# A change to a kernel

A Trainium2 kernel in Tile for eight cores. Each change is traced through the code before it is run; then its result is given, and at the end why.

## The inputs

From the reference program:

~~~python
D_MODEL = 1024
BATCH = 1
SEQ = 256
DEPTH = 2
GRID_W = 64
CTX_LEN = 256
HEAD_DIM = 64
HA = 4
DA = HEAD_DIM
HB = 8
KVB = 2
GB = HB // KVB
DH = HEAD_DIM
WINDOW = 128
BLOCK = 128
ROPE_BASE = 10000.0
N_EXPERTS = 16
N_GROUPS = 4
EXPERTS_PER_GROUP = N_EXPERTS // N_GROUPS
TOP_K = 2
D_EXPERT = 512
MOE_CHUNK = 128
EPS = 1e-6
NEG = -1e30
D_QA = HA * 2 * DA
D_VA = HA * 2 * DA
D_QB = HB * DH
D_KB = KVB * DH
D_IN = 2 * D_QA + D_VA + D_QB + 2 * D_KB
D_MIX_OUT = HA * 2 * DA + HB * DH
SPLITS = (D_QA, 2 * D_QA, 2 * D_QA + D_VA, 2 * D_QA + D_VA + D_QB, 2 * D_QA + D_VA + D_QB + D_KB)
kernel_name = "hybrid_diffattn_swa_moe_dit_block"
_drawn_inputs = setup_float32
def setup_float32(seed: int = 0) -> dict:
    key = jax.random.key(0)
    ks = jax.random.split(key, 20)
    def nrm(k, shape, s):
        return jax.random.normal(k, shape, jnp.float32) * s
    return {
        "x": nrm(ks[0], (BATCH, SEQ, D_MODEL), 1.0),
        "c": nrm(ks[1], (BATCH, D_MODEL), 1.0),
        "ctx": nrm(ks[2], (BATCH, CTX_LEN, D_MODEL), 1.0),
        "c_ctx": nrm(ks[3], (D_MODEL,), 1.0),
        "w_ada": nrm(ks[4], (DEPTH, D_MODEL, 6 * D_MODEL), 0.5 * D_MODEL ** -0.5),
        "b_ada": nrm(ks[5], (DEPTH, 6 * D_MODEL), 0.02),
        "norm_attn": 1.0 + nrm(ks[6], (DEPTH, D_MODEL), 0.05),
        "norm_ffn": 1.0 + nrm(ks[7], (DEPTH, D_MODEL), 0.05),
        "w_in": nrm(ks[8], (DEPTH, D_MODEL, D_IN), D_MODEL ** -0.5),
        "w_out": nrm(ks[9], (DEPTH, D_MIX_OUT, D_MODEL), D_MIX_OUT ** -0.5),
        "lambda_qk": nrm(ks[10], (DEPTH, 4, DA), 0.1),
        "subln": 1.0 + nrm(ks[11], (DEPTH, 2 * DA), 0.05),
        "sink": nrm(ks[12], (DEPTH, HB), 0.5),
        "w_router": nrm(ks[13], (D_MODEL, N_EXPERTS), D_MODEL ** -0.5),
        "b_router": nrm(ks[14], (N_EXPERTS,), 0.01),
        "w1": nrm(ks[15], (DEPTH, N_EXPERTS, D_MODEL, D_EXPERT), D_MODEL ** -0.5),
        "w3": nrm(ks[16], (DEPTH, N_EXPERTS, D_MODEL, D_EXPERT), D_MODEL ** -0.5),
        "w2": nrm(ks[17], (DEPTH, N_EXPERTS, D_EXPERT, D_MODEL), D_EXPERT ** -0.5),
        "norm_final": 1.0 + nrm(ks[18], (D_MODEL,), 0.05),
    }
def setup_float32(seed=0):
    import zlib
    import numpy as np
    out = dict(_drawn_inputs(seed))
    spreads = {}
    factors = {'lambda_qk': 3.661, 'sink': 24.006, 'subln': 2.9}
    for name, (base, spread) in spreads.items():
        noise = np.random.default_rng([zlib.crc32(name.encode()), seed]).standard_normal(out[name].shape)
        drawn = base * np.exp(spread * noise) if base else spread * noise
        out[name] = __import__('jax').numpy.asarray(drawn.astype(out[name].dtype))
    for name, factor in factors.items():
        out[name] = (out[name] * factor).astype(out[name].dtype)
    return out
def setup_inputs():
    return {k: jnp.asarray(v).astype(jnp.bfloat16) for k, v in setup_float32(0).items()}
~~~

## The kernel

This version passes the check below. Parts that the changes do not touch are left out, as marked.

~~~python
import math
import ml_dtypes
import numpy as np
import concourse.bass as bass
from concourse import mybir
ACT = mybir.ActivationFunctionType
ALU = mybir.AluOpType
AX = mybir.AxisListType
F32 = mybir.dt.float32
BF = mybir.dt.bfloat16
I32 = mybir.dt.int32
U32 = mybir.dt.uint32
GROUPS = [list(range(8))]
AXES = ("core_a", "core_b", "hbm")
EPS = 1e-6
NEG = -1e30
CAP = 128
# ... lines 18 to 28 left out
def _consts():
    p = np.arange(128)
    ident = np.eye(128, dtype=np.float32)
# ... lines 32 to 38 left out
    ones = np.ones((128, 128), np.float32)
    tau = np.arange(256)
    tok = 32 * ((tau % 128) // 16) + 16 * (tau // 128) + tau % 16
    mask = np.zeros((128, 2, 256), np.float32)
# ... lines 43 to 46 left out
    pos = np.where(((d % 64) // 32 == 0)[:, None], (tok // 64)[None, :], (tok % 64)[None, :]).astype(np.float32)
    ang = pos * inv[d % 16][:, None]
    cos, sin = np.cos(ang), np.sin(ang)
    sel = (p[:, None] % 16 == np.arange(16)[None, :]).astype(np.float32)
    iota = np.broadcast_to(np.arange(1, 129, dtype=np.float32), (128, 128))
    parts = dict(ident=ident, rot=rot, utri=utri, ones=ones, mask=mask.reshape(128, 512), cos=cos, sin=sin, sel=sel, iota=iota)
    off, cols = {}, 0
# ... lines 54 to 57 left out
def kernel(tc, ins, outs):
# ... lines 59 to 69 left out
    with es:
        cp = es.enter_context(tc.sbuf_pool(name="const", bufs=1))
        wp = es.enter_context(tc.sbuf_pool(name="weights", bufs=1))
        sb = es.enter_context(tc.sbuf_pool(name="work", bufs=1))
        wk = es.enter_context(tc.sbuf_pool(name="work2", bufs=2))
        ps = es.enter_context(tc.psum_pool(name="psum", bufs=1))
        def mm_ps(name):
            return ps.tile([128, 512], F32, tag="mm", bufs=5, name=name)
        def tr_ps(name):
            return ps.tile([128, 1024], BF, tag="tr", bufs=2, name=name)
        def sm_ps(name):
            return ps.tile([128, 128], F32, tag="sm", bufs=1, name=name)
        def gather(dst, dst_ap, src_ap, pattern, rearrange=False, **sizes):
            with tc.collective(replica_groups=GROUPS, shared_outs=[dst[:]], sems=1) as cc:
                (recv,) = cc.sems
                kw = dict(rearrange=pattern) if rearrange else dict(repeat=pattern)
                inc = cc.remote_dma_broadcast_einops(dst_ap, src_ap, remote_sem=recv, sizes=sizes or None, **kw)
                cc.wait_inc(recv, inc, acquire=[dst[:]])
        cTr = cp.tile([128, 2, 8], BF, name="cTr")
        sp.dma_start(out=cTr[:, 0, :], in_=ins["c"][0].rearrange("(p k) -> p k", p=128))
# ... lines 90 to 97 stand in the diff
                    ld.ins, after.ins.name, mybir.DependencyInfo(mybir.DependencyClass.Sync, mybir.DependencyReason.DATA),
                    reason="bulk load paced behind exchanges",
                )
        pieces = []
        def pump(n, after=None):
            for _ in range(min(n, len(pieces))):
                gated(pieces.pop(0)(), after)
        def load_ada(l):
            w = ins["w_ada"][l].rearrange("(p k) c -> p k c", k=8)
            def one(h):
                if l == 1 and h == 0:
                    wada.append(wp.tile([128, 8, 768], BF, tag="wada", bufs=1, name="wada1"))
                return sp.dma_start(out=wada[l][:, 2 * h:2 * h + 2, :], in_=w[:, 2 * h:2 * h + 2, :])
            for h in range(4):
                pieces.append(lambda h=h: one(h))
        load_ada(0)
        pump(4)
        xrow = sb.tile([64, 1024], BF, name="xrow")
        sp.dma_start(out=xrow[0:32, :], in_=ins["x"][0])
        sp.dma_start(out=xrow[32:64, :], in_=ins["ctx"][0])
        vrow = cp.tile([56, 128], BF, name="vrow")
# ... lines 119 to 133 left out
        brt = cp.tile([64, 16], BF, name="brt")
        pool.dma_start(out=brt[:], in_=ins["b_router"].partition_broadcast(64))
        rct = cp.tile([128, 32], F32, name="rct")
# ... lines 137 to 139 left out
        def cs(k):
            a, b = coff[k]
            return cst[:, a:b]
        ident, rot, utri, ones = cs("ident"), cs("rot"), cs("utri"), cs("ones")
        mask = cs("mask").rearrange("p (i k) -> p i k", i=2)
        pid = sp.partition_id()
        win, wout, wexp = [], [], []
        for l in range(2):
            win.append(wp.tile([128, 8, 448], BF, name=f"win{l}"))
# ... lines 149 to 159 left out
        def load_wout(l):
            w = ins["w_out"][l].rearrange("(k p) c -> p k c", p=128)
            wout.append(None)
            def one(h):
                if h == 0:
                    wout[l] = wp.tile([128, 8, 1024], BF, tag="wout", bufs=1, name=f"wout{l}")
                return sp.dma_start(out=wout[l][:, 2 * h:2 * h + 2, :], in_=w[:, 2 * h:2 * h + 2, :])
            for h in range(4):
                pieces.append(lambda h=h: one(h))
        def load_exp(l):
            d = {}
            wexp.append(d)
            def one(k, e, h):
                n = 4 if k == "w2" else 8
                if h == 0:
                    d[k, e] = wp.tile([128, n, 4096 // n], BF, tag="wexp", bufs=8, name=f"{k}_{l}_{e}")
                s = slice(h * n // 2, (h + 1) * n // 2)
                return sp.dma_start(out=d[k, e][:, s, :], in_=ins[k][l, e].rearrange("(k p) f -> p k f", p=128)[:, s, :])
            for k, e in (("w1", 0), ("w3", 0), ("w1", 1), ("w3", 1), ("w2", 0), ("w2", 1)):
                for h in range(2):
                    pieces.append(lambda k=k, e=e, h=h: one(k, e, h))
        load_win(0)
        pump(6)
        load_wout(0)
        load_exp(0)
        load_ada(1)
        load_win(1)
        load_wout(1)
        load_exp(1)
        t_ = tr_ps("vT_ps")
        pe.transpose(t_[:, 0:56], vrow[:], ident[0:56, 0:56])
# ... lines 191 to 201 stand in the diff
            pe.transpose(t_[:, k * 64:(k + 1) * 64], xrow[:, k * 128:(k + 1) * 128], ident[0:64, 0:64])
        dve.tensor_copy(xT[:].rearrange("p k r -> p (k r)"), t_[:, 0:512])
        wr = cp.tile([128, 8, 16], F32, name="wr")
# ... lines 205 to 210 stand in the diff
        dve.tensor_reduce(ls[:], lp[:].rearrange("p l j d -> p (l j) d"), AX.X, ALU.add)
        le = cp.tile([64, 4], F32, name="le")
        act.activation(le[:], ls[:], ACT.Exp)
        neglam, sublnT = [], []
        for l in range(2):
            lam_init = 0.8 - 0.6 * math.exp(-0.3 * l)
            t = cp.tile([64, 1], F32, name=f"neglam{l}")
            dve.scalar_tensor_tensor(out=t[:], in0=le[:, 2 * l + 1:2 * l + 2], scalar=-lam_init, in1=le[:, 2 * l:2 * l + 1], op0=ALU.add, op1=ALU.subtract)
            neglam.append(t)
            t = cp.tile([128, 1], F32, name=f"sublnT{l}")
# ... lines 221 to 227 stand in the diff
                    pe.matmul(p_[:, 2 * i:2 * i + 2], lhsT=wada[l][:, k, i * 128:(i + 1) * 128], rhs=cS[:, k, :], start=k == 0, stop=k == 7)
            own = sb.tile([128, 6, 2], F32, name=f"mod_own{l}")
            dve.tensor_tensor(
# ... lines 231 to 236 stand in the diff
            modv.append(v)
            for lst, c6, base in ((Aa, 1, 0), (Af, 4, 16)):
                t = sb.tile([128, 8, 2], F32, name=f"A{c6}_{l}")
# ... lines 240 to 298 stand in the diff
            t1 = wk.tile([128, 2, 256], F32, tag="f1", name="rope1")
            t2 = wk.tile([128, 2, 256], F32, tag="f2", name="rope2")
# ... lines 301 to 486 stand in the diff
            Sw = wk.tile([128, 4, 2, CAP], BF, tag="Sw", bufs=1, name="Sw")
            for t in range(ntl):
                for e in range(2):
                    j = 2 * t + e
# ... lines 491 to 533 stand in the diff
                        pe.matmul(p_[:], lhsT=u[:, f, :], rhs=W["w2", e][:, f, 512 * n:512 * n + 512], start=f == 0, stop=f == 3)
                    if n:
# ... lines 536 to 541 stand in the diff
                    for e in range(2):
                        pe.matmul(p_[:], lhsT=SwT[:, e, t, :], rhs=ysel[:, e, 512 * n:512 * n + 512], start=e == 0, stop=e == 1)
                    o = ysend[:, t, 512 * n:512 * n + 512]
                    if n:
# ... lines 546 to 569 stand in the diff
        for t in range(2):
            (sp if t else act).dma_start(out=ov[:, t], in_=fall[:, t, :])
~~~

## The check

Each version is built for the chip and then run in the instruction-level simulator with its race detector on. The run must end, and the outputs must be finite and agree with the reference within bounds. A version can fail by a data race, a semaphore race, a deadlock, NaN or inf, wrong values, a read of memory that it has not written, or a refusal by the build. The simulator fills memory that was never written with NaN and refuses most reads of bytes that still belong to an earlier tile. Tile gives a tile its slot at its first write; tiles of one tag take their slots in the order in which the code first writes them, while other ready work may be reordered; a deadlock over slots is found when the kernel is built. The race detector takes semaphore waits and drains, with what follows from them, as order. Queue order serves between TensorE's matmuls and transposes, except in the row-tile case below; on another engine it does not order a compute instruction's write after an earlier compute instruction's read, whatever the distance. It also counts as data races, when nothing orders them, two engines on one PSUM bank and 32-partition quadrant, reads included; two matmuls from different row tiles of one tiling mode into one bank and quadrant; and two Pool instructions in which different Q7 cores both read or both write the same 16 partitions, the cores being counted from each operand's start partition. A wait on an engine's compute instruction covers its earlier compute instructions. Most reads of SBUF or PSUM bytes last written under another tensor's name are refused, padding included.

## Change 1, to the kernel above

~~~diff
--- before.py
+++ after.py
@@ -90,8 +90,11 @@
         sp.dma_start(out=cTr[:, 1, :], in_=ins["c_ctx"].rearrange("(p k) -> p k", p=128))
         wada = []
         wada.append(wp.tile([128, 8, 768], BF, tag="wada", bufs=1, name="wada0"))
+        def actset(i):
+            act.add_instruction(mybir.InstLoadActFuncSet(act_func_set_id=i, name=nc.get_next_instruction_name(), engine=act.engine))
+        actset(6)
         epsb = cp.tile([128, 1], F32, name="epsb")
-        pool.memset(epsb[:], EPS)
+        dve.memset(epsb[:], EPS)
         def gated(ld, after):
             if after is not None:
                 tc.add_manual_dep(
@@ -191,11 +194,11 @@
         vT = cp.tile([128, 56], F32, name="vT")
         dve.tensor_copy(vT[:], t_[:, 0:56])
         cth = cp.tile([128, 2, 8], F32, name="cth")
-        act.activation(cth[:], cTr[:], ACT.Tanh, scale=0.5)
-        c1 = cp.tile([128, 2, 8], F32, name="c1")
-        dve.scalar_tensor_tensor(out=c1[:], in0=cth[:], scalar=1.0, in1=cTr[:], op0=ALU.add, op1=ALU.mult)
+        act.activation(cth[:], cTr[:], ACT.Exp, scale=-1.0)
+        dve.tensor_scalar(cth[:], cth[:], 1.0, None, ALU.add)
+        dve.reciprocal(cth[:], cth[:])
         cS = cp.tile([128, 8, 2], BF, name="cS")
-        dve.tensor_scalar(cS[:].rearrange("p k g -> p g k"), c1[:], 0.5, None, ALU.mult)
+        dve.tensor_tensor(cS[:].rearrange("p k g -> p g k"), cth[:], cTr[:], ALU.mult)
         xT = sb.tile([128, 8, 64], F32, name="xT")
         t_ = tr_ps("xT_ps")
         for k in range(8):
@@ -205,6 +208,8 @@
         pool.tensor_copy(wr[:], wrb[:])
         snf = cp.tile([128, 2], F32, name="snf")
         pool.tensor_copy(snf[:], snk[:])
+        brf = cp.tile([64, 16], F32, name="brf")
+        dve.scalar_tensor_tensor(out=brf[:], in0=rct[0:64, 0:16], scalar=-(2.0 ** -22), in1=brt[:], op0=ALU.mult, op1=ALU.add)
         lp = cp.tile([64, 2, 2, 64], F32, name="lp")
         dve.tensor_tensor(lp[:], lamr[:, :, 0::2, :], lamr[:, :, 1::2, :], ALU.mult)
         ls = cp.tile([64, 4], F32, name="ls")
@@ -221,7 +226,7 @@
             dve.tensor_scalar(t[:], vT[:, 52 + l:53 + l], 1.0 - lam_init, None, ALU.mult)
             sublnT.append(t)
         modv, Aa, Af = [], [], []
-        def ada(l):
+        def ada_mm(l):
             p_ = sm_ps(f"ada_ps{l}")
             for i in range(6):
                 for k in range(8):
@@ -231,6 +236,8 @@
                 own[:], p_[:, 0:12].rearrange("p (i g) -> p i g", g=2),
                 vT[:, 40 + 6 * l:46 + 6 * l].unsqueeze(2).to_broadcast([128, 6, 2]), ALU.add,
             )
+            return own
+        def ada_gather(l, own):
             full = sb.tile([128, 96], F32, name=f"mod{l}")
             gather(full, full[:].rearrange("p (r f) -> p r f", r=8), own[:].rearrange("p i g -> p (i g)"), "R p f -> S p R f")
             v = full[:].rearrange("p (c k g) -> p c k g", c=6, k=8)
@@ -240,59 +247,88 @@
                 g = vT[:, base + 8 * l:base + 8 * l + 8].unsqueeze(2).to_broadcast([128, 8, 2])
                 dve.scalar_tensor_tensor(out=t[:], in0=v[:, c6], scalar=1.0, in1=g, op0=ALU.add, op1=ALU.mult)
                 lst.append(t)
-        def rsqrt(dst, src_ps, n, scale, tagp):
-            n_ = src_ps.shape[0]
-            act.activation(dst, src_ps, ACT.Ln, scale=scale, bias=epsb[0:n_])
+        def rsqrt(dst, src_ps, scale):
+            act.activation(dst, src_ps, ACT.Ln, scale=scale, bias=epsb[0:src_ps.shape[0]])
             act.activation(dst, dst, ACT.Exp, scale=-0.5)
-        def xhat(nt):
-            xs = xT[:, :, 0:nt]
+        def ga(ap):
+            return ap.rearrange("p k (g a) -> p k g a", a=32)
+        def gb(v, ks, gs):
+            n, g = ks.stop - ks.start, gs.stop - gs.start
+            return v[:, ks, gs].unsqueeze(3).to_broadcast([128, n, g, 32])
+        def regions(nt, by_k):
+            if by_k or nt == 32:
+                return [(slice(4 * i, 4 * i + 4), slice(0, nt // 32)) for i in range(2)]
+            return [(slice(0, 8), slice(g, g + 1)) for g in range(2)]
+        def residual(parts, ys, gate, A, norm_ps, rows_ps=None):
+            tmp = wk.tile([128, 8, 64], F32, tag="tmp", bufs=1, name="tmp")
+            xA = wk.tile([128, 8, 64], F32, tag="xA", bufs=1, name="xA")
             sq = wk.tile([128, 8, 64], BF, tag="sq", name="sq")
-            act.activation(sq[:, :, 0:nt], xs, ACT.Square)
-            p_ = sm_ps("ss_ps")
+            for (ks, gs), y in zip(parts, ys):
+                s = slice(32 * gs.start, 32 * gs.stop)
+                if y is not None:
+                    dve.tensor_tensor(ga(tmp[:, ks, s]), ga(y), gb(gate, ks, gs), ALU.mult)
+                    dve.tensor_tensor(xT[:, ks, s], xT[:, ks, s], tmp[:, ks, s], ALU.add)
+                act.activation(sq[:, ks, s], xT[:, ks, s], ACT.Square)
+            for (ks, gs) in parts:
+                s = slice(32 * gs.start, 32 * gs.stop)
+                for k in range(ks.start, ks.stop):
+                    pe.matmul(norm_ps[:, s], lhsT=ones, rhs=sq[:, k, s], start=k == 0, stop=k == 7)
+            if rows_ps is not None:
+                n = 32 * parts[-1][1].stop
+                for k in range(8):
+                    pe.matmul(rows_ps[0:n], lhsT=sq[:, k, 0:n], rhs=ones[:, 0:1], start=k == 0, stop=k == 7)
+            for (ks, gs) in parts:
+                s = slice(32 * gs.start, 32 * gs.stop)
+                dve.tensor_tensor(ga(xA[:, ks, s]), ga(xT[:, ks, s]), gb(A, ks, gs), ALU.mult)
+            return xA
+        def warm(rhs, n):
+            w_ps = mm_ps("warm_ps")
+            for _ in range(n):
+                pe.matmul(w_ps[:, 0:rhs.shape[-1]], lhsT=ident, rhs=rhs, start=True, stop=True)
+        def shift_rows(l, nt):
+            B = modv[l][:, 3]
+            bx = wk.tile([128, 8, 64], F32, tag="xA", bufs=1, name="bx")
+            pool.tensor_copy(ga(bx[:, :, 0:nt]), gb(B, slice(0, 8), slice(0, nt // 32)))
+            p_ = sm_ps("bw_ps")
             for k in range(8):
-                pe.matmul(p_[:, 0:nt], lhsT=ones, rhs=sq[:, k, 0:nt], start=k == 0, stop=k == 7)
-            rs = wk.tile([128, 64], F32, tag="rs", name="rs")
-            rsqrt(rs[:, 0:nt], p_[:, 0:nt], nt, 1.0 / 1024, "nr")
-            xn = wk.tile([128, 8, 64], F32, tag="xn", bufs=1, name="xn")
-            dve.tensor_tensor(xn[:, :, 0:nt], xs, rs[:, 0:nt].unsqueeze(1).to_broadcast([128, 8, nt]), ALU.mult)
-            return xn
-        def modulate(xn, A, B, nt):
-            h = wk.tile([128, 8, 64], BF, tag="h", name="h")
-            for g in range(nt // 32):
-                s = slice(32 * g, 32 * g + 32)
-                a = A[:, :, g].unsqueeze(2).to_broadcast([128, 8, 32])
-                b = B[:, :, g].unsqueeze(2).to_broadcast([128, 8, 32])
-                dve.tensor_tensor(xn[:, :, s], xn[:, :, s], a, ALU.mult)
-                dve.tensor_tensor(h[:, :, s], xn[:, :, s], b, ALU.add)
-            return h
-        def add_gated(y_ps, gate, nt):
-            y = y_ps[:].rearrange("p (k r) -> p k r", k=8)
-            tmp = wk.tile([128, 8, 64], F32, tag="tmp", bufs=1, name="tmp")
-            for g in range(nt // 32):
-                s = slice(32 * g, 32 * g + 32)
-                b = gate[:, :, g].unsqueeze(2).to_broadcast([128, 8, 32])
-                dve.tensor_tensor(tmp[:, :, s], y[:, :, s], b, ALU.mult)
-                dve.tensor_tensor(xT[:, :, s], xT[:, :, s], tmp[:, :, s], ALU.add)
+                pe.matmul(p_[0:nt, 0:16], lhsT=bx[:, k, 0:nt], rhs=wr[:, k, :], start=k == 0, stop=k == 7)
+            bw = sb.tile([64, 16], F32, tag="Lbw", name=f"bw{l}")
+            dve.tensor_copy(bw[0:nt], p_[0:nt, 0:16])
+            bb = wk.tile([128, 8, 64], BF, tag="bb", bufs=1, name="bb")
+            pool.tensor_copy(bb[:, :, 0:nt], bx[:, :, 0:nt])
+            r_ps = tr_ps("br_ps")
+            for k in range(8):
+                pe.transpose(r_ps[0:nt, 128 * k:128 * k + 128], bb[:, k, 0:nt], ident)
+            brow = sb.tile([64, 1024], BF, tag="Lbrow", name=f"brow{l}")
+            act.copy(brow[0:nt, :], r_ps[0:nt, :])
+            return brow, bw
         def attention(l, h):
             nq = 4 if l == 0 else 2
             hT = sb.tile([128, 8, 512], BF, tag="hT", name=f"hT{l}")
             gather(hT, hT[:], h[:].rearrange("p k r -> p (k r)"), "R p f -> S p R f")
+            shifted = shift_rows(l, 16 * nq)
+            warm(h[:].rearrange("p k r -> p (k r)"), 8)
             hv = hT[:].rearrange("p r (k t a) -> p r k t a", k=8, t=4)
             qk = sb.tile([128, 2, 512], BF, tag="Lqk", name=f"qk{l}")
+            def proj(p_, c0, n, nt):
+                for k in range(8):
+                    pe.matmul(
+                        p_[0:n, 0:128 * nt].rearrange("p (t r a) -> p t r a", t=nt, r=8), lhsT=win[l][:, k, c0:c0 + n],
+                        rhs=hv[:, :, k, 0:nt, :].rearrange("p r t a -> p t r a"), start=k == 0, stop=k == 7,
+                    )
             for m in range(2):
                 nt = nq if m == 0 else 4
                 p_ = mm_ps(f"qk_ps{m}")
-                for k in range(8):
-                    pe.matmul(
-                        p_[:, 0:128 * nt].rearrange("p (t r a) -> p t r a", t=nt, r=8), lhsT=win[l][:, k, 128 * m:128 * m + 128],
-                        rhs=hv[:, :, k, 0:nt, :].rearrange("p r t a -> p t r a"), start=k == 0, stop=k == 7,
-                    )
+                proj(p_, 128 * m, 128, nt)
                 if m == 0:
                     ev = act.activation(qk[:, 0, 0:128 * nt], p_[:, 0:128 * nt], ACT.Copy, scale=0.125)
                     pump(2 if l == 0 else 1, ev)
                 else:
                     dve.tensor_copy(qk[:, 1, :], p_[:])
             v = sb.tile([128, 4, 192], BF, tag="Lv", name=f"v{l}")
+            vT_ = sb.tile([128, 2, 512], BF, tag="LvT", name=f"vTt{l}")
+            va_ps = mm_ps("va_ps")
+            proj(va_ps, 256, 128, 4)
             rp = mm_ps("rot_ps")
             for m in range(2):
                 pe.matmul(rp[:, 256 * m:256 * m + 256], lhsT=rot, rhs=qk[:, m, 0:256], start=True, stop=True)
@@ -301,186 +337,222 @@
             cosb = cs("cos").unsqueeze(1).to_broadcast([128, 2, 256])
             sinb = cs("sin").unsqueeze(1).to_broadcast([128, 2, 256])
             pool.tensor_tensor(t1[:], qk[:, :, 0:256], cosb, ALU.mult)
+            act.copy(vT_[:, 0, :], va_ps[:])
+            vb_ps = mm_ps("vb_ps")
+            proj(vb_ps, 384, 64, 4)
             dve.tensor_tensor(t2[:], rp[:].rearrange("p (m c) -> p m c", m=2), sinb, ALU.mult)
             ev = dve.tensor_tensor(qk[:, :, 0:256], t1[:], t2[:], ALU.add)
             pump(2 if l == 0 else 1, ev)
-            vT_ = sb.tile([128, 2, 512], BF, tag="LvT", name=f"vTt{l}")
-            for m, n in ((0, 128), (1, 64)):
-                p_ = mm_ps("v_ps")
-                for k in range(8):
-                    pe.matmul(
-                        p_[0:n].rearrange("p (t r a) -> p t r a", t=4, r=8), lhsT=win[l][:, k, 256 + 128 * m:256 + 128 * m + n],
-                        rhs=hv[:, :, k, :, :].rearrange("p r t a -> p t r a"), start=k == 0, stop=k == 7,
-                    )
-                act.copy(vT_[0:n, m, :], p_[0:n])
+            act.copy(vT_[0:64, 1, :], vb_ps[0:64])
+            snd = sb.tile([128, 4, 128], BF, tag="Lsnd", name=f"snd{l}")
+            snd2 = sb.tile([128, 4, 64], BF, tag="Lsnd2", name=f"snd2{l}")
+            items = [(0, t) for t in range(nq)] + [(1, t) for t in range(nq)]
+            st = {}
+            def scores(i):
+                b, t = items[i]
+                rows = slice(64 * b, 64 * b + 64)
+                k0, nk = (0, 4) if t < 2 else (2, 2)
+                cols = slice(128 * k0, 128 * (k0 + nk))
+                s_ps = mm_ps("s_ps")
+                sv = s_ps[:, 0:128 * nk]
+                masked = b == 1 and t < 2
+                pe.matmul(sv, lhsT=qk[rows, 0, 128 * t:128 * t + 128], rhs=qk[rows, 1, cols], start=True, stop=not masked)
+                if masked:
+                    pe.matmul(s_ps[:, 0:256], lhsT=ident, rhs=mask[:, t, :], start=False, stop=True)
+                negm = wk.tile([128, 1], F32, tag="negm", bufs=4, name="negm")
+                if b == 0:
+                    dve.tensor_reduce(negm[:], sv, AX.X, ALU.max, negate=True)
+                else:
+                    mx = wk.tile([128, 1], F32, tag="mx", bufs=4, name="mx")
+                    dve.tensor_reduce(mx[:], sv, AX.X, ALU.max)
+                    dve.tensor_scalar(negm[:], mx[:], snf[:, l:l + 1], -1.0, ALU.max, ALU.mult)
+                st[i] = dict(b=b, t=t, k0=k0, nk=nk, sv=sv, negm=negm)
+            def expo(i):
+                d = st[i]
+                n = 128 * d["nk"]
+                d["P"] = wk.tile([128, 512], BF, tag="P", bufs=3, name="P")
+                d["sm"] = wk.tile([128, 1], F32, tag="sum", bufs=4, name="sum")
+                ev = act.activation(d["P"][:, 0:n], d["sv"], ACT.Exp, bias=d["negm"][:], accum_out=d["sm"][:])
+                pump(1 if l == 0 else 2, ev)
+                if d["b"] == 1:
+                    d["se"] = wk.tile([128, 1], F32, tag="se", bufs=4, name="se")
+                    act.activation(d["se"][:], snf[:, l:l + 1], ACT.Exp, bias=d["negm"][:])
+            def flip(i):
+                d = st[i]
+                n = 128 * d["nk"]
+                pt_ps = tr_ps("pt_ps")
+                for k in range(d["nk"]):
+                    pe.transpose(pt_ps[:, 128 * k:128 * k + 128], d["P"][:, 128 * k:128 * k + 128], ident)
+                d["PT"] = wk.tile([128, 512], BF, tag="PT", bufs=3, name="PT")
+                if i % 2 == 0:
+                    dve.tensor_copy(d["PT"][:, 0:n], pt_ps[:, 0:n])
+                else:
+                    act.copy(d["PT"][:, 0:n], pt_ps[:, 0:n])
+            def values(i):
+                d = st[i]
+                b, t = d["b"], d["t"]
+                rinv = wk.tile([128, 1], F32, tag="rinv", bufs=4, name="rinv")
+                if b == 1:
+                    dve.tensor_tensor(d["sm"][:], d["sm"][:], d["se"][:], ALU.add)
+                dve.reciprocal(rinv[:], d["sm"][:])
+                o_ps = mm_ps("o_ps")
+                vc = slice(0, 128) if b == 0 else slice(128, 192)
+                for k in range(d["nk"]):
+                    pe.matmul(o_ps[:, vc], lhsT=d["PT"][:, 128 * k:128 * k + 128], rhs=v[:, d["k0"] + k, vc], start=k == 0, stop=k == d["nk"] - 1)
+                dve.tensor_scalar((snd if b == 0 else snd2)[:, t, :], o_ps[:, vc], rinv[:], None, ALU.mult)
+            scores(0)
+            scores(1)
             vt_ps = tr_ps("vt_ps")
             for t in range(4):
                 pe.transpose(vt_ps[:, 192 * t:192 * t + 128], vT_[:, 0, 128 * t:128 * t + 128], ident)
                 pe.transpose(vt_ps[:, 192 * t + 128:192 * t + 192], vT_[0:64, 1, 128 * t:128 * t + 128], ident[0:64, 0:64])
-            dve.tensor_copy(v[:].rearrange("p t c -> p (t c)"), vt_ps[:, 0:768])
-            snd = sb.tile([128, 4, 128], BF, tag="Lasend", name=f"asend{l}")
-            snd2 = sb.tile([128, 4, 64], BF, tag="Lasend2", name=f"asend2{l}")
-            order = (2, 3, 0, 1) if l == 0 else (0, 1)
-            for t in order:
-                k0 = 0 if t < 2 else 2
-                nk = 4 - k0
-                cols = slice(128 * k0, 512)
-                o_ps = mm_ps("o_ps")
-                for b in range(2):
-                    rows = slice(64 * b, 64 * b + 64)
-                    s_ps = mm_ps("s_ps")
-                    sv = s_ps[:, 0:128 * nk]
-                    masked = b == 1 and t < 2
-                    pe.matmul(sv, lhsT=qk[rows, 0, 128 * t:128 * t + 128], rhs=qk[rows, 1, cols], start=True, stop=not masked)
-                    if masked:
-                        pe.matmul(s_ps[:, 0:256], lhsT=ident, rhs=mask[:, t, :], start=False, stop=True)
-                    negm = wk.tile([128, 1], F32, tag="negm", bufs=4, name="negm")
-                    sm = wk.tile([128, 1], F32, tag="sum", bufs=4, name="sum")
-                    P = wk.tile([128, 512], BF, tag="P", bufs=3, name="P")
-                    if b == 0:
-                        dve.tensor_reduce(negm[:], sv, AX.X, ALU.max, negate=True)
-                    else:
-                        mx = wk.tile([128, 1], F32, tag="mx", bufs=4, name="mx")
-                        dve.tensor_reduce(mx[:], sv, AX.X, ALU.max)
-                        dve.tensor_scalar(negm[:], mx[:], snf[:, l:l + 1], -1.0, ALU.max, ALU.mult)
-                    ev = act.activation(P[:, 0:128 * nk], sv, ACT.Exp, bias=negm[:], accum_out=sm[:])
-                    pump(1 if l == 0 else 2, ev)
-                    if b == 1:
-                        se = wk.tile([128, 1], F32, tag="se", bufs=4, name="se")
-                        act.activation(se[:], snf[:, l:l + 1], ACT.Exp, bias=negm[:])
-                        dve.tensor_tensor(sm[:], sm[:], se[:], ALU.add)
-                    rinv = wk.tile([128, 1], F32, tag="rinv", bufs=4, name="rinv")
-                    dve.reciprocal(rinv[:], sm[:])
-                    pt_ps = tr_ps("pt_ps")
-                    for k in range(nk):
-                        pe.transpose(pt_ps[:, 128 * k:128 * k + 128], P[:, 128 * k:128 * k + 128], ident)
-                    PT = wk.tile([128, 512], BF, tag="PT", bufs=3, name="PT")
-                    if b == 0:
-                        dve.tensor_copy(PT[:, 0:128 * nk], pt_ps[:, 0:128 * nk])
-                    else:
-                        act.copy(PT[:, 0:128 * nk], pt_ps[:, 0:128 * nk])
-                    vc = slice(0, 128) if b == 0 else slice(128, 192)
-                    for k in range(nk):
-                        pe.matmul(o_ps[:, vc], lhsT=PT[:, 128 * k:128 * k + 128], rhs=v[:, k0 + k, vc], start=k == 0, stop=k == nk - 1)
-                    dve.tensor_scalar((snd if b == 0 else snd2)[:, t, :], o_ps[:, vc], rinv[:], None, ALU.mult)
+            expo(0)
+            act.copy(v[:].rearrange("p t c -> p (t c)"), vt_ps[:, 0:768])
+            n = len(items)
+            for i in range(n):
+                if i + 2 < n:
+                    scores(i + 2)
+                if i + 1 < n:
+                    expo(i + 1)
+                flip(i)
+                if i >= 1:
+                    values(i - 1)
+            values(n - 1)
             nr = 16 * nq
             rec = sb.tile([64, 8, 128], BF, tag="Larecv", name=f"arecv{l}")
             rec2 = sb.tile([64, 8, 64], BF, tag="Larecv2", name=f"arecv2{l}")
             pat = "R (S a) t c -> S (t a) R c"
             with tc.collective(replica_groups=GROUPS, shared_outs=[rec[:], rec2[:]], sems=2) as cc:
                 i0 = cc.remote_dma_broadcast_einops(rec[0:nr], snd[:, 0:nq, :], remote_sem=cc.sems[0], rearrange=pat, sizes=dict(a=16))
+                cc.wait_inc(cc.sems[0], i0, acquire=[rec[:]])
                 i1 = cc.remote_dma_broadcast_einops(rec2[0:nr], snd2[:, 0:nq, :], remote_sem=cc.sems[1], rearrange=pat, sizes=dict(a=16))
-                cc.wait_inc(cc.sems[0], i0, acquire=[rec[:]])
                 cc.wait_inc(cc.sems[1], i1, acquire=[rec2[:]])
-            d = wk.tile([64, 4, 128], F32, tag="f1", name="dd")
+            d = wk.tile([64, 4, 128], BF, tag="dd", bufs=1, name="dd")
             dve.scalar_tensor_tensor(out=d[0:nr], in0=rec[0:nr, 1::2, :], scalar=neglam[l][0:nr], in1=rec[0:nr, 0::2, :], op0=ALU.mult, op1=ALU.add)
-            dsq = wk.tile([64, 4, 128], F32, tag="f2", name="dsq")
-            act.activation(dsq[0:nr], d[0:nr], ACT.Square)
-            ss = wk.tile([64, 4], F32, tag="dss", name="dss")
-            dve.tensor_reduce(ss[0:nr], dsq[0:nr], AX.X, ALU.add)
-            rs = wk.tile([64, 4], F32, tag="drs", name="drs")
-            rsqrt(rs[0:nr], ss[0:nr], 4, 1.0 / 128, f"dr{l}")
-            dn = wk.tile([64, 4, 128], BF, tag="dn", bufs=1, name="dn")
-            dve.tensor_tensor(dn[0:nr], d[0:nr], rs[0:nr].unsqueeze(2).to_broadcast([nr, 4, 128]), ALU.mult)
             mix_ps = tr_ps("mix_ps")
             mixT = wk.tile([128, 8, 64], BF, tag="mixT", bufs=1, name="mixT")
             mv = mix_ps[:, 0:512].rearrange("p (k r) -> p k r", k=8)
             for j in range(4):
-                pe.transpose(mv[:, 4 + j, 0:nr], rec2[0:nr, 2 * j:2 * j + 2, :].rearrange("p j c -> p (j c)"), ident[0:nr, 0:nr])
+                pe.transpose(mv[:, j, 0:nr], d[0:nr, j, :], ident[0:nr, 0:nr])
+            dsq = wk.tile([128, 4, 64], BF, tag="dsq", bufs=1, name="dsq")
+            act.activation(dsq[:, :, 0:nr], mv[:, 0:4, 0:nr], ACT.Square)
+            ds_ps = mm_ps("ds_ps")
+            dsv = ds_ps[:, 0:256].rearrange("p (j r) -> p j r", j=4)[:, :, 0:nr]
+            pe.matmul(dsv, lhsT=ones, rhs=dsq[:, :, 0:nr], start=True, stop=True)
+            rs = wk.tile([128, 4, 64], F32, tag="drs", bufs=1, name="drs")
+            rsqrt(rs[:, :, 0:nr], dsv, 1.0 / 128)
+            dve.scalar_tensor_tensor(out=mixT[:, 0:4, 0:nr], in0=mv[:, 0:4, 0:nr], scalar=sublnT[l][:], in1=rs[:, :, 0:nr], op0=ALU.mult, op1=ALU.mult)
+            mix2 = tr_ps("mix2")
+            mv2 = mix2[:, 0:256].rearrange("p (k r) -> p k r", k=4)
             for j in range(4):
-                pe.transpose(mv[:, j, 0:nr], dn[0:nr, j, :], ident[0:nr, 0:nr])
-            act.copy(mixT[:, 4:8, 0:nr], mv[:, 4:8, 0:nr])
-            dve.tensor_scalar(mixT[:, 0:4, 0:nr], mv[:, 0:4, 0:nr], sublnT[l][:], None, ALU.mult)
-            y_ps = mm_ps("oy_ps")
-            yv = y_ps[:].rearrange("p (k r) -> p k r", k=8)
-            for c in range(8):
-                for k in range(8):
-                    pe.matmul(yv[:, c, 0:nr], lhsT=wout[l][:, k, 128 * c:128 * c + 128], rhs=mixT[:, k, 0:nr], start=k == 0, stop=k == 7)
-            add_gated(y_ps, modv[l][:, 2], nr)
-        def route(xn, B, nt):
-            hf = wk.tile([128, 8, 64], F32, tag="tmp", bufs=1, name="hf")
-            for g in range(nt // 32):
-                s = slice(32 * g, 32 * g + 32)
-                pool.tensor_tensor(hf[:, :, s], xn[:, :, s], B[:, :, g].unsqueeze(2).to_broadcast([128, 8, 32]), ALU.add)
+                pe.transpose(mv2[:, j, 0:nr], rec2[0:nr, 2 * j:2 * j + 2, :].rearrange("p j c -> p (j c)"), ident[0:nr, 0:nr])
+            act.copy(mixT[:, 4:8, 0:nr], mv2[:, :, 0:nr])
+            ys = []
+            for hh in range(2):
+                y_ps = mm_ps("oy_ps")
+                yv = y_ps[:, 0:256].rearrange("p (k r) -> p k r", k=4)
+                for c in range(4):
+                    for k in (4, 5, 6, 7, 0, 1, 2, 3):
+                        pe.matmul(yv[:, c, 0:nr], lhsT=wout[l][:, k, 512 * hh + 128 * c:512 * hh + 128 * c + 128], rhs=mixT[:, k, 0:nr], start=k == 4, stop=k == 3)
+                ys.append(yv[:, :, 0:nr])
+            return ys, shifted
+        def route(xA, rsr, bw, nt):
             p_ = sm_ps("rt_ps")
             for k in range(8):
-                pe.matmul(p_[0:nt, 0:16], lhsT=hf[:, k, 0:nt], rhs=wr[:, k, :], start=k == 0, stop=k == 7)
+                pe.matmul(p_[0:nt, 0:16], lhsT=xA[:, k, 0:nt], rhs=wr[:, k, :], start=k == 0, stop=k == 7)
             def tl(n, w, dt=F32):
                 return wk.tile([64, w], dt, tag=n, name=n)
             s, sbb = tl("r_s", 16), tl("r_sb", 16)
-            act.activation(s[0:nt], p_[0:nt, 0:16], ACT.Exp, scale=-1.0)
+            dve.scalar_tensor_tensor(out=s[0:nt], in0=p_[0:nt, 0:16], scalar=rsr[0:nt], in1=bw[0:nt], op0=ALU.mult, op1=ALU.add)
+            act.activation(s[0:nt], s[0:nt], ACT.Exp, scale=-1.0)
+            actset(0)
             dve.tensor_scalar(s[0:nt], s[0:nt], 1.0, None, ALU.add)
             dve.reciprocal(s[0:nt], s[0:nt])
-            dve.tensor_tensor(sbb[0:nt], s[0:nt], brt[0:nt], ALU.add)
+            dve.tensor_tensor(sbb[0:nt], s[0:nt], brf[0:nt], ALU.add)
             s4 = sbb[0:nt].rearrange("p (g e) -> p g e", g=4)
             pr = wk.tile([64, 4, 6], F32, tag="r_pr", name="r_pr")
             dve.tensor_tensor(pr[0:nt, :, 0:3], s4[:, :, 0:3], s4[:, :, 1:4], ALU.add)
             dve.tensor_tensor(pr[0:nt, :, 3:5], s4[:, :, 0:2], s4[:, :, 2:4], ALU.add)
             dve.tensor_tensor(pr[0:nt, :, 5:6], s4[:, :, 0:1], s4[:, :, 3:4], ALU.add)
-            gs = tl("r_gs", 8)
-            pool.memset(gs[0:nt, 4:8], NEG)
-            dve.tensor_reduce(gs[0:nt, 0:4], pr[0:nt], AX.X, ALU.max)
-            g8, gi, gf = tl("r_g8", 8), tl("r_gi", 8, U32), tl("r_gf", 1)
-            dve.max(g8[0:nt], gs[0:nt])
-            dve.max_index(gi[0:nt], g8[0:nt], gs[0:nt])
-            dve.tensor_copy(gf[0:nt], gi[0:nt, 0:1])
-            mk = tl("r_mk", 16)
-            dve.tensor_scalar(mk[0:nt], rct[0:nt, 16:32], gf[0:nt], NEG, ALU.not_equal, ALU.mult)
-            dve.tensor_tensor(mk[0:nt], mk[0:nt], sbb[0:nt], ALU.add)
-            v8, vi, vf = tl("r_v8", 8), tl("r_vi", 8, U32), tl("r_vf", 2)
+            gs, gm = tl("r_gs", 4), tl("r_gm", 1)
+            dve.tensor_reduce(gs[0:nt], pr[0:nt], AX.X, ALU.max)
+            dve.tensor_reduce(gm[0:nt], gs[0:nt], AX.X, ALU.max)
+            mk4, mk = tl("r_mk4", 4), tl("r_mk", 16)
+            dve.tensor_scalar(mk4[0:nt], gs[0:nt], gm[0:nt], NEG, ALU.is_lt, ALU.mult)
+            dve.tensor_tensor(mk[0:nt].rearrange("p (g e) -> p g e", g=4), s4, mk4[0:nt].unsqueeze(2).to_broadcast([nt, 4, 4]), ALU.add)
+            v8 = tl("r_v8", 8)
             dve.max(v8[0:nt], mk[0:nt])
-            dve.max_index(vi[0:nt], v8[0:nt], mk[0:nt])
-            dve.tensor_copy(vf[0:nt], vi[0:nt, 0:2])
-            oh = tl("r_oh", 16)
-            dve.tensor_scalar(oh[0:nt], rct[0:nt, 0:16], vf[0:nt, 0:1], None, ALU.is_equal)
-            dve.scalar_tensor_tensor(out=oh[0:nt], in0=rct[0:nt, 0:16], scalar=vf[0:nt, 1:2], in1=oh[0:nt], op0=ALU.is_equal, op1=ALU.add)
             w, ws = tl("r_w", 16), tl("r_ws", 1)
-            dve.tensor_tensor(w[0:nt], oh[0:nt], s[0:nt], ALU.mult)
+            dve.scalar_tensor_tensor(out=w[0:nt], in0=mk[0:nt], scalar=v8[0:nt, 1:2], in1=s[0:nt], op0=ALU.is_ge, op1=ALU.mult)
             dve.tensor_reduce(ws[0:nt], w[0:nt], AX.X, ALU.add)
             dve.reciprocal(ws[0:nt], ws[0:nt])
             cmb = tl("r_cmb", 16)
             dve.tensor_scalar(cmb[0:nt], w[0:nt], ws[0:nt], None, ALU.mult)
             return cmb
-        def moe(l, h, xn, B):
+        def moe(l, ys, shifted):
             nt = 64 if l == 0 else 32
             ntl = nt // 16
+            brow, bw = shifted
+            parts = regions(nt, True)
+            n_ps = sm_ps("ss_ps")
+            xA = residual(parts, ys, modv[l][:, 2], Af[l], n_ps[:, 0:64], n_ps[:, 64:65])
+            rsr = wk.tile([64, 1], F32, tag="rsr", name="rsr")
+            rsqrt(rsr[0:nt], n_ps[0:nt, 64:65], 1.0 / 1024)
+            xb = wk.tile([128, 8, 64], BF, tag="h", name="xb")
+            for ks, gs in parts:
+                act.copy(xb[:, ks, 0:nt], xA[:, ks, 0:nt])
             r_ps = tr_ps("row_ps")
             rows = sb.tile([64, 1024], BF, tag="Lrows", name=f"rows{l}")
             for k in range(8):
-                pe.transpose(r_ps[0:nt, 128 * k:128 * k + 128], h[:, k, 0:nt], ident)
-            act.copy(rows[0:nt, 0:512], r_ps[0:nt, 0:512])
-            dve.tensor_copy(rows[0:nt, 512:1024], r_ps[0:nt, 512:1024])
+                pe.transpose(r_ps[0:nt, 128 * k:128 * k + 128], xb[:, k, 0:nt], ident)
+            for i in range(2):
+                c = slice(512 * i, 512 * i + 512)
+                dve.scalar_tensor_tensor(out=rows[0:nt, c], in0=r_ps[0:nt, c], scalar=rsr[0:nt], in1=brow[0:nt, c], op0=ALU.mult, op1=ALU.add)
             hrow = sb.tile([128, 4, 1024], BF, tag="hrow", name=f"hrow{l}")
             gather(hrow, hrow[:, 0:ntl, :], rows[0:nt], "R (t a) c -> S (R a) t c", a=16)
-            cmb = route(xn, B, nt)
+            cmb = route(xA, rsr, bw, nt)
             wme = sb.tile([128, 4, 2], F32, tag="Lwme", name=f"wme{l}")
             gather(wme, wme[:, 0:ntl, :], cmb[0:nt], "R (t a) (S e) -> S (R a) t e", rearrange=True, a=16, e=2)
+            warm(xb[:].rearrange("p k r -> p (k r)")[:, 0:8 * nt], 512 // nt)
             n2 = 2 * ntl
             wv = wme[:, 0:ntl, :].rearrange("p t e -> p (t e)")
-            mf = sb.tile([128, 8], F32, tag="Lmf", name=f"mf{l}")
             mb = sb.tile([128, 8], BF, tag="Lmb", name=f"mb{l}")
-            dve.tensor_scalar(mf[:, 0:n2], wv, 0.0, None, ALU.is_gt)
-            dve.tensor_copy(mb[:, 0:n2], mf[:, 0:n2])
+            dve.tensor_scalar(mb[:, 0:n2], wv, 0.0, None, ALU.is_gt)
             wh = sb.tile([128, 8], F32, tag="Lwh", name=f"wh{l}")
-            dve.tensor_scalar(wh[:, 0:n2], wv, 0.5, None, ALU.mult)
             pp = sm_ps("pos_ps")
             pe.matmul(pp[:, 0:n2], lhsT=utri, rhs=mb[:, 0:n2], start=True, stop=False)
             for j in range(1, ntl):
                 pe.matmul(pp[:, 2 * j:n2], lhsT=ones, rhs=mb[:, 0:n2 - 2 * j], start=False, stop=j == ntl - 1)
+            dve.tensor_scalar(wh[:, 0:n2], wv, 0.5, None, ALU.mult)
             pos = sb.tile([128, 8], F32, tag="Lpos", name=f"pos{l}")
-            dve.scalar_tensor_tensor(out=pos[:, 0:n2], in0=pp[:, 0:n2], scalar=1.0, in1=mf[:, 0:n2], op0=ALU.add, op1=ALU.mult)
+            dve.scalar_tensor_tensor(out=pos[:, 0:n2], in0=pp[:, 0:n2], scalar=1.0, in1=mb[:, 0:n2], op0=ALU.add, op1=ALU.mult)
             ysend = sb.tile([128, 4, 1024], BF, tag="ysend", name=f"ysend{l}")
             moe_block(l, ntl, hrow, pos, wh, ysend, 0)
+            actset(6)
+            own = ada_mm(1) if l == 0 else None
+            yrecv = sb.tile([128, 4, 1024], BF, tag="hT", name=f"yrecv{l}")
+            with tc.collective(replica_groups=GROUPS, shared_outs=[yrecv[:, 0:2], yrecv[:, 2:4]], sems=2) as cc:
+                incs = []
+                for g in range(ntl // 2):
+                    t = slice(2 * g, 2 * g + 2)
+                    incs.append(cc.remote_dma_broadcast_einops(
+                        yrecv[:, t, :], ysend[:, t, :], remote_sem=cc.sems[g], rearrange="R (S a) t c -> S (R a) t c", sizes=dict(a=16)))
+                for g in range(ntl // 2):
+                    cc.wait_inc(cc.sems[g], incs[g], acquire=[yrecv[:, 2 * g:2 * g + 2]])
             if l == 0:
-                ada(1)
-            yrecv = sb.tile([128, 4, 1024], BF, tag="hT", name=f"yrecv{l}")
-            gather(yrecv, yrecv[:, 0:ntl, :], ysend[:, 0:ntl, :], "R (S a) t c -> S (R a) t c", rearrange=True, a=16)
-            y_ps = mm_ps("my_ps")
-            yv = y_ps[:].rearrange("p (k r) -> p k r", k=8)
-            for t in range(ntl):
-                for k in range(8):
-                    pe.matmul(yv[:, k, 16 * t:16 * t + 16], lhsT=yrecv[:, t, 128 * k:128 * k + 128], rhs=cs("sel"), start=True, stop=True)
-            add_gated(y_ps, modv[l][:, 5], nt)
+                ada_gather(1, own)
+            parts = regions(nt, False)
+            ys = []
+            for ks, gs in parts:
+                y_ps = mm_ps("my_ps")
+                nk, n = ks.stop - ks.start, 32 * (gs.stop - gs.start)
+                yv = y_ps[:, 0:nk * n].rearrange("p (k r) -> p k r", k=nk)
+                for t in range(2 * gs.start, 2 * gs.stop):
+                    for k in range(ks.start, ks.stop):
+                        o = 16 * (t - 2 * gs.start)
+                        pe.matmul(yv[:, k - ks.start, o:o + 16], lhsT=yrecv[:, t, 128 * k:128 * k + 128], rhs=cs("sel"), start=True, stop=True)
+                ys.append(yv)
+            return parts, ys
         def moe_block(l, ntl, hrow, pos, wh, ysend, b):
             W = wexp[l]
             S = wk.tile([128, 4, 2, CAP], BF, tag="S", bufs=1, name="S")
@@ -491,43 +563,51 @@
                     dve.tensor_scalar(S[:, t, e, :], cs("iota"), pos[:, j:j + 1], None, ALU.is_equal)
                     pool.tensor_scalar(Sw[:, t, e, :], cs("iota"), pos[:, j:j + 1], wh[:, j:j + 1], ALU.is_equal, ALU.mult)
             hs = wk.tile([128, 8, 2, CAP], BF, tag="hs", bufs=1, name="hs")
-            for k2 in range(4):
-                p_ = mm_ps("hs_ps")
+            hp = [mm_ps(f"hs_ps{k2}") for k2 in range(4)]
+            order = [(t, k2) for t in range(ntl) for k2 in (0, 1)] + [(t, k2) for k2 in (2, 3) for t in range(ntl)]
+            for t, k2 in order:
                 for kk in range(2):
                     k = 2 * k2 + kk
-                    for t in range(ntl):
-                        pe.matmul(p_[:, 256 * kk:256 * kk + 256], lhsT=hrow[:, t, 128 * k:128 * k + 128], rhs=S[:, t].rearrange("p e c -> p (e c)"), start=t == 0, stop=t == ntl - 1)
-                o = hs[:, 2 * k2:2 * k2 + 2].rearrange("p k e c -> p (k e c)")
-                if k2 % 2:
-                    ev = act.copy(o, p_[:])
-                else:
-                    ev = dve.tensor_copy(o, p_[:])
-                if l == 0:
-                    pump(2, ev)
-                elif k2 == 0:
-                    pump(99, ev)
+                    pe.matmul(hp[k2][:, 256 * kk:256 * kk + 256], lhsT=hrow[:, t, 128 * k:128 * k + 128], rhs=S[:, t].rearrange("p e c -> p (e c)"), start=t == 0 and kk == 0, stop=t == ntl - 1 and kk == 1)
+                if t == ntl - 1:
+                    o = hs[:, 2 * k2:2 * k2 + 2].rearrange("p k e c -> p (k e c)")
+                    if k2 == 3:
+                        act.copy(o[:, 0:256], hp[k2][:, 0:256])
+                        ev = dve.tensor_copy(o[:, 256:512], hp[k2][:, 256:512])
+                    elif k2 % 2:
+                        ev = act.copy(o, hp[k2][:])
+                    else:
+                        ev = dve.tensor_copy(o, hp[k2][:])
+                    if l == 0:
+                        pump(2, ev)
+                    elif k2 == 0:
+                        pump(99, ev)
             SwT = wk.tile([128, 2, 4, 128], BF, tag="SwT", bufs=1, name="SwT")
             ysel = wk.tile([128, 2, 1024], BF, tag="ysel", bufs=1, name="ysel")
-            for e in range(2):
-                a_ps, b_ps = mm_ps("a_ps"), mm_ps("b_ps")
-                for nm, q_ in (("w1", a_ps), ("w3", b_ps)):
-                    for f in range(4):
-                        for k in range(8):
-                            pe.matmul(q_[:, CAP * f:CAP * f + CAP], lhsT=W[nm, e][:, k, 128 * f:128 * f + 128], rhs=hs[:, k, e, :], start=k == 0, stop=k == 7)
+            def up(nm, e):
+                q_ = mm_ps(nm + "_ps")
+                for f in range(4):
+                    for k in range(8):
+                        pe.matmul(q_[:, CAP * f:CAP * f + CAP], lhsT=W[nm, e][:, k, 128 * f:128 * f + 128], rhs=hs[:, k, e, :], start=k == 0, stop=k == 7)
+                return q_
+            def glu(e, a_ps, b_ps):
                 th = wk.tile([128, 512], F32, tag="f1", name="th")
                 ev = act.activation(th[:], a_ps[:], ACT.Tanh, scale=0.5)
-                if l == 0 and e == 0:
-                    pump(8, ev)
-                elif l == 0:
-                    pump(4, ev)
+                if l == 0:
+                    pump(8 if e == 0 else 4, ev)
                 u1 = wk.tile([128, 512], F32, tag="f2", name="u1")
                 dve.scalar_tensor_tensor(out=u1[:], in0=th[:], scalar=1.0, in1=a_ps[:], op0=ALU.add, op1=ALU.mult)
                 u = wk.tile([128, 4, CAP], BF, tag="u", name="u")
-                dve.tensor_tensor(u[:].rearrange("p f c -> p (f c)"), u1[:], b_ps[:], ALU.mult)
+                for i in range(2):
+                    c = slice(256 * i, 256 * i + 256)
+                    dve.tensor_tensor(u[:].rearrange("p f c -> p (f c)")[:, c], u1[:, c], b_ps[:, c], ALU.mult)
+                return u
+            def weights_t(e):
                 st = tr_ps("swt_ps")
                 for t in range(ntl):
                     pe.transpose(st[:, 128 * t:128 * t + 128], Sw[:, t, e, :], ident)
                 act.copy(SwT[:, e, 0:ntl, :].rearrange("p t c -> p (t c)"), st[:, 0:128 * ntl])
+            def down(e, u):
                 for n in range(2):
                     p_ = mm_ps("ys_ps")
                     for f in range(4):
@@ -536,6 +616,16 @@
                         act.copy(ysel[:, e, 512 * n:512 * n + 512], p_[:])
                     else:
                         dve.tensor_copy(ysel[:, e, 512 * n:512 * n + 512], p_[:])
+            a0 = up("w1", 0)
+            b0 = up("w3", 0)
+            u0 = glu(0, a0, b0)
+            a1 = up("w1", 1)
+            weights_t(0)
+            down(0, u0)
+            b1 = up("w3", 1)
+            u1_ = glu(1, a1, b1)
+            weights_t(1)
+            down(1, u1_)
             for t in range(ntl):
                 for n in range(2):
                     p_ = mm_ps("yt_ps")
@@ -546,24 +636,39 @@
                         act.copy(o, p_[:])
                     else:
                         dve.tensor_copy(o, p_[:])
-        ada(0)
+        def shape_h(parts, ys, l):
+            n_ps = sm_ps("ss_ps")
+            gate = modv[l - 1][:, 5] if l else None
+            xA = residual(parts, ys, gate, Aa[l], n_ps[:, 0:64])
+            rs = wk.tile([128, 64], F32, tag="rs", name="rs")
+            rsqrt(rs[:], n_ps[:, 0:64], 1.0 / 1024)
+            h = wk.tile([128, 8, 64], BF, tag="h", name="h")
+            hb = wk.tile([128, 8, 64], BF, tag="hb", bufs=1, name="hb")
+            for ks, gs in regions(64, True):
+                n = ks.stop - ks.start
+                dve.tensor_tensor(hb[:, ks, :], xA[:, ks, :], rs[:].unsqueeze(1).to_broadcast([128, n, 64]), ALU.mult)
+                dve.tensor_tensor(ga(h[:, ks, :]), ga(hb[:, ks, :]), gb(modv[l][:, 0], ks, gs), ALU.add)
+            return h
+        ada_gather(0, ada_mm(0))
+        parts, ys = regions(64, True), [None, None]
         for l in range(2):
-            xn = xhat(64)
-            h = modulate(xn, Aa[l], modv[l][:, 0], 64)
-            attention(l, h)
-            nt = 64 if l == 0 else 32
-            xn = xhat(nt)
-            h = modulate(xn, Af[l], modv[l][:, 3], nt)
-            moe(l, h, xn, modv[l][:, 3])
-        xn = xhat(32)
-        f = wk.tile([128, 8, 64], BF, tag="h", name="fin")
-        dve.tensor_tensor(f[:, :, 0:32], xn[:, :, 0:32], vT[:, 32:40].unsqueeze(2).to_broadcast([128, 8, 32]), ALU.mult)
+            h = shape_h(parts, ys, l)
+            ys, shifted = attention(l, h)
+            parts, ys = moe(l, ys, shifted)
+        n_ps = sm_ps("ss_ps")
+        nf = vT[:, 32:40].unsqueeze(2)
+        xA = residual(parts, ys, modv[1][:, 5], nf, n_ps[:, 0:64], n_ps[:, 64:65])
+        rsr = wk.tile([64, 1], F32, tag="rsr", name="rsr")
+        rsqrt(rsr[0:32], n_ps[0:32, 64:65], 1.0 / 1024)
+        xb = wk.tile([128, 8, 64], BF, tag="h", name="xb")
+        for ks, gs in parts:
+            act.copy(xb[:, ks, 0:32], xA[:, ks, 0:32])
         r_ps = tr_ps("fin_ps")
         for k in range(8):
-            pe.transpose(r_ps[0:32, 128 * k:128 * k + 128], f[:, k, 0:32], ident)
+            pe.transpose(r_ps[0:32, 128 * k:128 * k + 128], xb[:, k, 0:32], ident)
         frow = sb.tile([32, 1024], BF, name="frow")
-        act.copy(frow[:, 0:512], r_ps[0:32, 0:512])
-        dve.tensor_copy(frow[:, 512:1024], r_ps[0:32, 512:1024])
+        act.activation(frow[:, 0:512], r_ps[0:32, 0:512], ACT.Copy, scale=rsr[0:32])
+        dve.tensor_scalar(frow[:, 512:1024], r_ps[0:32, 512:1024], rsr[0:32], None, ALU.mult)
         fall = sb.tile([128, 4, 1024], BF, tag="hrow", name="fall")
         gather(fall, fall[:, 0:2, :], frow[:], "R (t a) c -> S (R a) t c", a=16)
         ov = outs[0][0].rearrange("(r t a) c -> r t a c", r=8, t=2)
~~~

### Trace

Step 1. Inventory by hunk.
- Prologue: adds `actset`, which loads activation set 6. `epsb` is set on Vector.
- `cth`/`cS`: the Tanh form becomes `Exp`, add, reciprocal, multiply.
- `brf`: new [64,16] F32.
- `ada` splits into `ada_mm` (tag sm) and `ada_gather`.
- `xhat`, `modulate` and `add_gated` give way to `residual` (tags tmp, xA, sq), `regions`, `warm` (tag mm) and `shift_rows` (xA, bb, Lbw, Lbrow, sm, tr).
- `attention`: a scores/expo/flip/values pipeline, two output banks, `mix_ps`/`mix2`, and a reordered send and wait.
- `route`: new masks with `is_lt`/`is_ge`. `moe`: `n_ps` holds two results, `xb` (tag h), two-semaphore return, `warm` on `xb`.
- `moe_block`: four open `hp` banks and reordered stages. `shape_h`: h and hb. Tail: row scale applied at evacuation.

Step 2. Silu and `brf`. Exp(-c), +1, reciprocal and times c give c·sigmoid(c), equal to the old 0.5·(1+tanh)·c. `cth` is fully written by the activation before the in-place operations. `brf` reads `rct[0:64, 0:16]` and `brt`, both in SBUF from partition 0. If those `rct` columns hold indices, as their removed use in `is_equal` suggests, the largest shift is 15·2^-22. The operands are legal.

Step 3. Does `n_ps` lose a sum when the second group starts in the same bank? In `residual` with `regions(64, True)`, both parts have s = 0:64. k=0 carries `start`, k=4..7 continue in the second part, and k=7 stops. The `rows_ps` matmul with `start=k == 0` then clears only written-bits. The PSUM page of the Trainium skill says that data stays when bits are cleared, and the first group is already complete. With `regions(64, False)`, g=0 finishes k=0..7 in columns 0:32 before g=1 starts. No partial sum is open at either clear.

Step 4. `hp` uses `start=t == 0 and kk == 0`. For k2=0, t=0, kk=0 clears the whole bank and writes 0:256. Then kk=1 has no start, finds clear bits and overwrites 256:512. t=1, 2 and 3 add. For k2=3 the same sequence runs with all t consecutive. At layer 1, ntl=2 and t=1, kk=1 stops. The sums are right. Scalar and Vector both read `hp[3]`, but it is one tensor, and Tile serializes a same-bank pair within a tensor.

Step 5. Slots. Tag mm has five. `hp` takes four, and its evacuations depend only on finished matmuls. Later a0, b0, a1 and two `ys_ps` make five, with a0/b0 released by `glu(0)` before they are needed. In attention, `scores(i+2)` holds at most three score banks beside one `o_ps`. P has three buffers, with P(i+1) and P(i) live. Tag tr has two: `mix_ps` lives until `mixT` and `mix2` takes the other. Tag sm is sequential: `ss_ps`, `bw_ps`, `ss_ps`, `rt_ps`, `pos_ps`, `ada_ps`. No cycle appears.

Step 6. Shapes of `ys`. Attention returns [128,4,nr] twice, which fits `regions(nt, True)`: ks 0:4 and 4:8. Moe at layer 0 returns [128,8,32] per g; t=2, gs.start=1 gives o=0, and t=3 gives o=16. At layer 1 nk=4 and n=32, so 128 columns, with t=0 and 1. The output order 4,5,6,7,0,1,2,3 has start at 4 and stop at 3, so each column group is complete.

Step 7. Operands. `mixT` takes `mv` from PSUM and `rs` from SBUF. `rows` takes `r_ps` and SBUF `brow`. `route` takes `p_` and SBUF `bw`. No Vector instruction takes two PSUM tensors. Pool touches only `bx`, `bb` and modulation data, all in SBUF.

Step 8. Route algebra. `xA` is x·A, `rsr` is the row's reciprocal root and `bw` is B·wr, so `rsr·(xA·wr)+bw` equals the old logits. Rows likewise use `brow`. `is_ge` against the second of eight maxima picks two. This holds.

Step 9. The `rec`/`rec2` sends each have their own semaphore and acquire. In the return exchange at layer 1, `range(ntl // 2)` is range(1), so only `sems[0]` is sent and waited on, and `yrecv[:, 2:4]` is not read because t is 0 and 1. No wait is left without an increment.

Step 10. Does every `warm` read written bytes? The first is `warm(h[:].rearrange("p k r -> p (k r)"), 8)`. `shape_h` writes h through `regions(64, True)`, columns 0:64 of k 0:4 and 4:8, so all 512 elements are covered in both layers.

Step 11. The second is `warm(xb[:].rearrange("p k r -> p (k r)")[:, 0:8 * nt], 512 // nt)`. `xb` has shape [128, 8, 64] and is written by `act.copy(xb[:, ks, 0:nt], xA[:, ks, 0:nt])`.
- Layer 0, nt=64: the writes cover r=0..63 of all k. The read is 0:512, all written.
- Layer 1, nt=32: the writes cover flat elements 64k..64k+31. The read is 0:256, which is k=0..3 with r=0..63. Elements 32..63, 96..127, 160..191 and 224..255 have no writer under this tile.

What lies in those bytes? Tag h has two buffers and its tiles are first written as h (layer 0), `xb` (layer 0), h (layer 1), `xb` (layer 1) and the tail's `xb`. In rotation the fourth takes the slot of layer 0's `xb`; in either slot the bytes were written by an earlier, fully filled tile. So 16 matmuls (512 // 32) stream bytes belonging to an earlier tile. `w_ps` is never read, so no value is harmed, but the read itself is what the check refuses.

Step 12. Other narrow accesses at layer 1: `bx[:, k, 0:nt]`, `bb[:, k, 0:nt]`, `brow[0:nt, c]`, `sq[:, k, 0:n]` with n=32, and the tail's `xb[:, k, 0:32]` all stay inside their writes. Only the flattened `warm` slice overreaches.

Step 13. Weighing. The SBUF total cannot be formed with lines left out, and no operand rule or slot cycle was found broken. The layer 1 `warm` read occurs on every schedule, because nothing ever writes r=32..63 of that `xb`. The forecast is a refused read of another tile's bytes, in the second layer's expert phase, with layer 0 running clean before it.

Verdict before the run: it reads memory that it has not written, or goes out of bounds (chance of passing: 6 in 100).

### Result

The version read memory that it had not written, or went out of bounds.

~~~text
concourse.bass_interp.WorkerFailure: Worker process crashed during simulation: 1 (exit code 1), 2 (exit code 1), 4 (exit code 1), 7 (exit code 1), 8 (exit code 1)
Worker 1 raised RuntimeError: Attempt to read data for sbuf tensor xb_1578 (id: 214) accessed memory that's potentially conflicting with
- xb_709 (line 501, id: 117)
(The other workers' errors are in this exception's `raised`, and on stderr.)
~~~

## Trying a fix

Step 11 found it. `xb_1578` (id 214) is likely layer 1's `xb`, read flattened by `warm`; `xb_709` (id 117, line 501) is then layer 0's, whose bytes fill the unwritten halves. The patch makes `warm` read the written blocks alone.

~~~diff
--- before.py
+++ after.py
@@ -284,6 +284,7 @@
         def warm(rhs, n):
             w_ps = mm_ps("warm_ps")
+            wv = w_ps[:].rearrange("p (k r) -> p k r", k=8)[:, :, 0:rhs.shape[-1]]
             for _ in range(n):
-                pe.matmul(w_ps[:, 0:rhs.shape[-1]], lhsT=ident, rhs=rhs, start=True, stop=True)
+                pe.matmul(wv, lhsT=ident, rhs=rhs, start=True, stop=True)
         def shift_rows(l, nt):
             B = modv[l][:, 3]
@@ -308,5 +309,5 @@
             gather(hT, hT[:], h[:].rearrange("p k r -> p (k r)"), "R p f -> S p R f")
             shifted = shift_rows(l, 16 * nq)
-            warm(h[:].rearrange("p k r -> p (k r)"), 8)
+            warm(h[:], 8)
             hv = hT[:].rearrange("p r (k t a) -> p r k t a", k=8, t=4)
             qk = sb.tile([128, 2, 512], BF, tag="Lqk", name=f"qk{l}")
@@ -514,5 +515,5 @@
             wme = sb.tile([128, 4, 2], F32, tag="Lwme", name=f"wme{l}")
             gather(wme, wme[:, 0:ntl, :], cmb[0:nt], "R (t a) (S e) -> S (R a) t e", rearrange=True, a=16, e=2)
-            warm(xb[:].rearrange("p k r -> p (k r)")[:, 0:8 * nt], 512 // nt)
+            warm(xb[:, :, 0:nt], 512 // nt)
             n2 = 2 * ntl
             wv = wme[:, 0:ntl, :].rearrange("p t e -> p (t e)")
~~~

Both `act.copy` calls together write exactly `xb[:, :, 0:nt]`, so no byte of the older tile is read. Each layer 1 matmul still streams 256 columns, inside one bank, with the stepped three-dimensional form that `dsv` already uses. No tile or space is added. The remaining risk is a fault that the crash hid: a race, an activation set out of place, or wrong values at the end. Every other layer 1 read printed stays inside its writes. Chance of passing: 85 in 100.

The patched version passed the check.

The patched version passed the check; it was not run on a chip. The patch cures the fault: each `warm` matmul in layer 1 now streams only the written columns. It keeps both calls, their repeat counts and their widths: 256 columns for the `xb` call in layer 1, 512 for the others. It gives up only the contiguous layout of the operand and of the `warm_ps` output in that 256-column call. Another place to mend is the `xb` tile itself, with `nt` as its last size (not run).

## Why change 1 failed

The deciding rule is the check's: most reads of bytes last written under another tensor's name are refused, also when nothing uses the product. Before the change no `warm` existed, and the readers of the part-filled tiles of tag h took `h[:, k, 0:nt]` and `f[:, k, 0:32]`, within their writes. On a chip the stale bytes would reach only `warm_ps`, which nothing reads, and later users of that bank begin with `start`, so only the checker objects (not run).

The trace in hindsight. The forecast was right, and step 11 decided it; the message names a later `xb` over an earlier one. The tail's `xb` is read only where it was written, and the run with the changed `warm` passed, so the reader was the fourth tile of tag h on the bytes of layer 0's `xb`. Step 7 is false in "Pool touches only `bx`, `bb` and modulation data": Pool also computes `t1` from `qk` and the cosine table, `Sw` from `iota`, `pos` and `wh`, and copies `wr` and `snf`. All are SBUF tiles, so its conclusion stands. Step 2 inferred the content of `rct` from its removed use, since the lines that fill it are left out. The SBUF total that step 13 left open, the slots of step 5 and the values of steps 2 to 8 are settled for this check by the patched version, which keeps those lines.

To carry over. When a partly filled tile is flattened before slicing, map the slice back to the original axes for every loop value of the size: `[:, 0:8 * nt]` equals the written part only when `nt` fills the row. Check this even for a read whose result is thrown away.
